# A change to a kernel

A Trainium2 kernel in raw Bass for eight cores. Each change is traced through the code before it is run; then its result is given, and at the end why.

## The inputs

From the reference program:

~~~python
D_MODEL = 1024
BATCH = 4
SEQ = 8192
DEPTH = 2
CHUNK = 64
Q_BLOCK = 128
FOX_HEADS = 8
FOX_HEAD_DIM = 64
FOX_WIDTH = FOX_HEADS * FOX_HEAD_DIM
CONV_WIDTH = 512
CONV_K = 3
EVEN_IN = 3 * FOX_WIDTH + FOX_HEADS + 3 * CONV_WIDTH
EVEN_MIX = FOX_WIDTH + CONV_WIDTH
GMLP_BLOCK = 128
GMLP_GROUPS = 8
GMLP_WIDTH = D_MODEL
GMLP_GROUP_DIM = GMLP_WIDTH // GMLP_GROUPS
FFN_HIDDEN = -(-8 * D_MODEL // (3 * 256)) * 256
ALPHA = (2.0 * DEPTH) ** 0.25
BETA = (8.0 * DEPTH) ** -0.25
N_EVEN = (DEPTH + 1) // 2
N_ODD = DEPTH // 2
LN_EPS = 1e-5
kernel_name = "fox_shortconv_gmlp_deepnorm_trunk"
def setup_inputs(seed: int = 0) -> dict:
    key = jax.random.key(seed)
    ks = jax.random.split(key, 20)
    nrm = jax.random.normal
    f32 = jnp.float32
    return {
        "x": nrm(ks[0], (BATCH, SEQ, D_MODEL), f32),
        "even_w_in": nrm(ks[1], (N_EVEN, D_MODEL, EVEN_IN), f32) * D_MODEL ** -0.5,
        "even_b_f": jax.random.uniform(ks[2], (N_EVEN, FOX_HEADS), f32, 1.0, 5.0),
        "even_conv_w": nrm(ks[3], (N_EVEN, CONV_K, CONV_WIDTH), f32) * CONV_K ** -0.5,
        "even_w_out": nrm(ks[4], (N_EVEN, EVEN_MIX, D_MODEL), f32) * (EVEN_MIX ** -0.5 * BETA),
        "odd_w_in": nrm(ks[5], (N_ODD, D_MODEL, 2 * GMLP_WIDTH), f32) * D_MODEL ** -0.5,
        "odd_v_ln_g": 1.0 + 0.1 * nrm(ks[6], (N_ODD, GMLP_WIDTH), f32),
        "odd_v_ln_b": 0.1 * nrm(ks[7], (N_ODD, GMLP_WIDTH), f32),
        "odd_w_s": nrm(ks[8], (N_ODD, GMLP_GROUPS, GMLP_BLOCK, GMLP_BLOCK), f32) * GMLP_BLOCK ** -0.5,
        "odd_b_s": 1.0 + 0.1 * nrm(ks[9], (N_ODD, GMLP_GROUPS, GMLP_BLOCK), f32),
        "odd_w_out": nrm(ks[10], (N_ODD, GMLP_WIDTH, D_MODEL), f32) * (GMLP_WIDTH ** -0.5 * BETA),
        "mix_ln_g": 1.0 + 0.1 * nrm(ks[11], (DEPTH, D_MODEL), f32),
        "mix_ln_b": 0.1 * nrm(ks[12], (DEPTH, D_MODEL), f32),
        "ffn_w_in": nrm(ks[13], (DEPTH, D_MODEL, 2 * FFN_HIDDEN), f32) * D_MODEL ** -0.5,
        "ffn_w_out": nrm(ks[14], (DEPTH, FFN_HIDDEN, D_MODEL), f32) * (FFN_HIDDEN ** -0.5 * BETA),
        "ffn_ln_g": 1.0 + 0.1 * nrm(ks[15], (DEPTH, D_MODEL), f32),
        "ffn_ln_b": 0.1 * nrm(ks[16], (DEPTH, D_MODEL), f32),
    }
~~~

## The kernel

This version passes the check below. Parts that the changes do not touch are left out, as marked.

~~~python
import numpy as np
from contextlib import ExitStack
import concourse.bass as bass
import concourse.mybir as mybir
from concourse.bass_utils import run_bass_kernel_spmd
F32 = mybir.dt.float32
BF16 = mybir.dt.bfloat16
AF = mybir.ActivationFunctionType
ALU = mybir.AluOpType
D = 1024
KC = 8
SEQ = 8192
NOWN = 4096
H = 8
# ... lines 15 to 19 left out
ENGS = ['pe', 'act', 'dve', 'pool', 'sp']
# ... lines 21 to 23 left out
class Tile:
    def __init__(self, S, ap, lo, hi, name):
# ... lines 26 to 31 left out
        S.tiles.append(self)
    def k(self, *sub):
        return ('T', self.id) + sub
    def f3(self, d1, d2):
        return self.f[:, 0:d1 * d2].rearrange("p (a b) -> p a b", a=d1, b=d2)
    def b3(self, d1, d2):
        return self.b[:, 0:d1 * d2].rearrange("p (a b) -> p a b", a=d1, b=d2)
class Sched:
# ... lines 40 to 46 left out
    def claim(self, key, deps):
        t = self.tiles[key[1]]
        t.keys.add(key)
        for o in self.tiles:
            if o is t or o.hi <= t.lo or o.lo >= t.hi or not o.keys:
                continue
            o.dead = True
            for k in o.keys:
                w = self.last_writer.get(k)
                if w is not None:
# ... lines 57 to 63 left out
    def add(self, eng, fns, reads=(), writes=(), dkey=None):
# ... lines 65 to 69 left out
        op.is_dma = dkey is not None
# ... lines 71 to 86 left out
        for k in writes:
# ... lines 88 to 90 left out
            if w is not None:
# ... lines 92 to 98 left out
        deps.pop(id(op), None)
        op.deps = list(deps.values())
        for r in reads:
            rd = self.readers.setdefault(r, {'eng': {}, 'dma': []})
            if op.is_dma:
                rd['dma'].append(op)
# ... lines 105 to 110 left out
        self.ops[eng].append(op)
        return op
    def emit(self, stack):
# ... lines 114 to 137 left out
        def run_engine(e, eng):
            waited = {}
            for op in self.ops[e]:
# ... lines 141 to 161 left out
                if (not op.is_dma) and op.sig is not None:
                    ins.then_inc(eng_sems[op.sig[0]], 1)
            if e == 'sp':
# ... lines 165 to 180 left out
        def _(eng):
            run_engine('sp', eng)
# ... lines 183 to 185 left out
NSEG = 5
AHEAD = 3
XT0 = 1488
R0 = XT0 + 16384
def build():
# ... lines 191 to 202 left out
    w_in0 = din("w_in0", [D, 3080])
# ... lines 204 to 219 left out
    KT_s = scratch("KT_s", [H, 70, SEQ], BF16)
    KC_s = scratch("KC_s", [3, 8, 64, 128], BF16)
    QC_s = scratch("QC_s", [3, 8, 64, 128], BF16)
    V_s = scratch("V_s", [H, 8, 128, 8, 128], BF16)
# ... lines 224 to 230 left out
    with st:
        arena = st.enter_context(nc.sbuf_tensor("arena", [128, AW], F32))
        bpairs = [st.enter_context(nc.psum_tensor(f"bpair{i}", [128, 1024], F32)) for i in range(4)]
        banks = [bpairs[i // 2][:, (i % 2) * 512:(i % 2 + 1) * 512] for i in range(8)]
        S = Sched(nc)
        rot = {'n': 0, 'set': list(range(8))}
        def nb():
# ... lines 238 to 255 left out
        lnscr = [dict(st=C.t(12, 'st', 2), mv=C.t(2, 'mv', 2), ve=C.t(1, 've', 2), rs=C.t(1, 'rs', 2), nb=C.t(1, 'nb', 2)) for _ in range(8)]
# ... lines 257 to 267 left out
        A = Area(XT0, XT0 + 4 * 2048)
# ... lines 269 to 274 left out
        A = Area(R0, R0 + 14848)
        kseg = [A.t(512, 'kseg') for _ in range(NSEG)]
        vseg = [A.t(512, 'vseg') for _ in range(NSEG)]
# ... lines 278 to 282 left out
        A = Area(R0 + 14848, AW)
# ... lines 284 to 295 left out
        Wbch = [A.t(768, 'Wbch') for _ in range(8)]
        xvst = [Tile(S, arena, Wbch[0].lo + i * 1024, Wbch[0].lo + (i + 1) * 1024, 'xvst') for i in range(4)]
        xkst = [Tile(S, arena, Wbch[0].lo + 4096 + i * 256, Wbch[0].lo + 4352 + i * 256, 'xkst') for i in range(8)]
# ... lines 299 to 305 left out
        A = Area(R0 + 14848, R0 + 29696)
# ... lines 307 to 312 left out
        RB = R0
        W1s = [[Tile(S, arena, RB + 32256 + i * 1024, RB + 32256 + (i + 1) * 1024, 'W1r') for i in range(3)] for _ in range(2)]
        gbv = Tile(S, arena, RB + 34304, RB + 35328, 'gbv')
        def ffn_areas():
            A = Area(RB, RB + 11264)
            W2 = [A.t(512, 'W2') for _ in range(NJ)]
            A = Area(RB + 11264, RB + 16896)
            aTt = [A.t(2816, 'aTt') for _ in range(2)]
            A = Area(RB + 16896, RB + 24064)
# ... lines 322 to 324 left out
            A = Area(RB + 29696, RB + 32256)
            sg = [A.t(256, 'sg') for _ in range(2)]
            ast = [A.t(512, 'ast') for _ in range(4)]
            return dict(W2=W2, aTt=aTt, Z=Z, xb=xb, gb=gb, sg=sg, ast=ast)
        F0 = ffn_areas()
        Wuv = [Tile(S, arena, RB + 24064 + i * 1024, RB + 24064 + (i + 1) * 1024, 'Wuv') for i in range(8)]
        A = Area(RB, RB + 16896)
# ... lines 332 to 335 left out
        vs = [A.t(1024, 'vs') for _ in range(3)]
        wsT = A.t(512, 'wsT')
        xb3 = [A.t(512, 'xb3') for _ in range(2)]
        vln = [Tile(S, arena, RB + 22016 + i * 512, RB + 22016 + (i + 1) * 512, 'vln') for i in range(4)]
# ... lines 340 to 343 left out
        def ld(tile_key, dst, src, dk, eng='sp', extra=()):
            S.add(eng, lambda e: e.dma_start(out=dst, in_=src), reads=extra, writes=[tile_key], dkey=dk)
        def w_load(tl, src, dk, after=()):
            n = src.shape[1]
            S.add('pool', lambda e: e.dma_start(out=tl.b[:, 0:n], in_=src), reads=list(after), writes=[tl.k()], dkey=dk)
        def xo_keys(t):
            return [XO[t].k(k) for k in range(8)] if t == 0 else [XO[t].k()]
        def xo_load(t, after=()):
            S.add('pool', lambda e: e.dma_start(out=XO[t].b3(8, 512), in_=xTown[t]), reads=list(after), writes=[XO[t].k()], dkey=('xo', t % 4))
        def xth_load(t):
            S.add('pool', lambda e: e.dma_start(out=xth.b3(8, 512), in_=xToth[t]), writes=[xth.k()], dkey='xth')
        for k in range(8):
            if k % 2 == 0:
                S.add('pool', lambda e, k=k: e.dma_start(out=XO[0].b3(8, 512)[:, k:k + 2, :], in_=xTown[0, :, k:k + 2, :]),
                      writes=[XO[0].k(k), XO[0].k(k + 1)], dkey=('xo0', k))
            w_load(Wkv[k], w_in0[k * 128:(k + 1) * 128, 512:1536], ('wkv', k))
        S.add('dve', lambda e: e.memset(Wf.f, 0.0), writes=[Wf.k()])
        ld(Wf.k(), Wf.b3(8, 8), w_in0[:, 1536:1544].rearrange("(k p) n -> p k n", p=128), 'c2', 'pool')
        xth_load(0)
        for k in range(8):
            w_load(Wq[k], w_in0[k * 128:(k + 1) * 128, 0:512], ('wq', k % 4))
# ... lines 365 to 374 left out
        for v_ in vring:
            vo = v_.b3(8, 256).rearrange("p (h two) (b c) -> p h two b c", two=2, c=128)
# ... lines 377 to 380 left out
        S.add('sp', [lambda e, r=r: e.dma_start(out=KT_s[:, 67 + r, :], in_=onesrow.b[0:8, :]) for r in range(3)],
              reads=[onesrow.k()], writes=[('KTo',)], dkey='c15')
        segs = [(qt, h, u) for qt in range(8) for h in range(H) for u in range(qt + 1)]
        def load_seg(n):
            qt, h, u = segs[n]
            sl = n % NSEG
            S.add('sp', lambda e: e.dma_start(out=kseg[sl].b[0:70, :], in_=KT_s[h, :, u * 1024:(u + 1) * 1024]),
                  reads=[('KTd', u, 0, h // 2), ('KTd', u, 1, h // 2), ('KTc', u), ('KTo',)], writes=[kseg[sl].k()], dkey=('sgK', sl))
            S.add('sp', lambda e: e.dma_start(out=vseg[sl].b, in_=V_s[h, u].rearrange("p b c -> p (b c)")),
                  reads=[('Vd', u, ab, i) for ab in range(2) for i in range(2)], writes=[vseg[sl].k()], dkey=('sgV', sl))
# ... lines 391 to 394 left out
        def group(lhs, rhs, reads, rows=128):
            for k0 in range(0, KC, CH):
                yield CH
                if k0 == 0:
                    bk, bkk = nb()
                S.add('pe', [mm(bk[0:rows, :], lhs(kc), rhs(kc), kc == 0, kc == 7) for kc in range(k0, k0 + CH)], reads=reads, writes=[bkk])
                grp['open'] = k0 + CH < KC
            return bk, bkk
        def k_evict(t, ab, hp, bk, bkk):
            ks = kring[cnt['k'] % 16] if cnt['k'] < 24 else kst[cnt['k'] % 8]
# ... lines 405 to 411 stand in the diff
            bb = cnt['v'] % 2
            cnt['v'] += 1
            vo = vt.b3(8, 256).rearrange("p (h two) (b c) -> p h two b c", two=2, c=128)
            vp = bk.rearrange("p (h two c) -> p h two c", h=4, two=2)
            S.add('act', [lambda e: e.copy(out=vo[:, :, 0, bb, 0:64], in_=vp[:, :, 0, :]),
                          lambda e: e.copy(out=vo[:, :, 1, bb, 64:128], in_=vp[:, :, 1, :])],
# ... lines 418 to 424 stand in the diff
        def f_group(t, ab):
            x3, xk = src_of(t, ab)
            fs = fst[cnt['f'] % 2]
            cnt['f'] += 1
            hx = 2 * t + ab
            fb, fbk = yield from group(lambda kc: Wf.b[:, kc * 8:kc * 8 + 72], lambda kc: x3[:, kc, :], xk + [Wf.k()], 72)
            S.add('dve', lambda e: e.tensor_scalar(out=fs.f[0:8, :], in0=fb[0:8, :], scalar1=bft.f[0:8, 0:1], scalar2=None, op0=ALU.add),
                  reads=[fbk, bft.k()], writes=[fs.k()])
            S.add('sp', lambda e: e.dma_start(out=f_s[t, :, ab * 512:(ab + 1) * 512], in_=fs.f[0:8, :]), reads=[fs.k()], writes=[('f_s', hx)], dkey=('fst', fs.lo))
        def k_groups(t, ab):
            x3, xk = src_of(t, ab)
            for hp in range(4):
                bk, bkk = yield from group(lambda kc: Wkv[kc].b[:, hp * 128:(hp + 1) * 128], lambda kc: x3[:, kc, :], xk + [w.k() for w in Wkv])
                k_evict(t, ab, hp, bk, bkk)
# ... lines 439 to 443 left out
        def q_groups(t):
            x3, xk = src_of(t, 0)
            qs = qsl[t % 2]
            q3 = qs.b3(8, 512)
            assert t < 2 or att['qt'] > t - 2
            for hp in range(4):
                bk, bkk = yield from group(lambda kc: Wq[kc].b[:, hp * 128:(hp + 1) * 128], lambda kc: x3[:, kc, :], xk + [w.k() for w in Wq])
                for o in range(2):
                    S.add('dve', lambda e, bk=bk, o=o, hp=hp: e.tensor_scalar(out=q3[0:64, 2 * hp + o, :], in0=bk[o * 64:(o + 1) * 64, :], scalar1=0.125, scalar2=None, op0=ALU.mult),
                          reads=[bkk], writes=[qs.k(2 * hp + o)])
        def gates_load(t):
            f = f64[t % 2]
            S.add('sp', lambda e: e.dma_start(out=f.f[0:64, :], in_=f_s[t].rearrange("h (b c) -> (h b) c", c=128)),
                  reads=[('f_s', 2 * t), ('f_s', 2 * t + 1)], writes=[f.k()], dkey=('f64', t % 2))
        def gates_a(t):
            f, c = f64[t % 2], cs[t % 2]
            S.add('act', lambda e: e.activation(out=f.f[0:64, :], in_=f.f[0:64, :], func=AF.Exp, scale=-1.0), reads=[f.k()], writes=[f.k()])
            S.add('act', lambda e: e.activation(out=f.f[0:64, :], in_=f.f[0:64, :], func=AF.Ln, bias=1.0, scale=1.0), reads=[f.k()], writes=[f.k()])
            S.add('dve', lambda e: e.tensor_tensor_scan(out=c.f[0:64, :], data0=onesf.f[0:64, :], data1=f.f[0:64, :], initial=0.0, op0=ALU.mult, op1=ALU.add),
                  reads=[f.k(), onesf.k()], writes=[c.k()])
        def gates_b(t):
            c, kp, qp = cs[t % 2], kparts[t % 2], qparts[t % 2]
            o3 = ordm.f[0:64, :].rearrange("p (m q) -> p m q", m=2)
            bk, bkk = nb()
# ... lines 468 to 471 left out
            k3, q3 = kp.b3(3, 128), qp.b3(3, 128)
# ... lines 473 to 476 left out
            S.add('dve', lambda e: e.tensor_scalar(out=q3[0:64, :, :], in0=k3[0:64, :, :], scalar1=-1.0, scalar2=None, op0=ALU.mult), reads=[kp.k(r) for r in range(3)], writes=[qp.k()])
            S.add('sp', lambda e: e.dma_start(out=KC_s[:, t].rearrange("r p c -> p r c"), in_=k3[0:64]), reads=[kp.k(r) for r in range(3)], writes=[('KC', t)], dkey=('kc', t % 2))
            S.add('sp', lambda e: e.dma_start(out=QC_s[:, t].rearrange("r p c -> p r c"), in_=q3[0:64]), reads=[qp.k()], writes=[('QC', t)], dkey=('qc', t % 2))
            S.add('sp', [lambda e, r=r: e.dma_start(out=KT_s[:, 64 + r, t * 1024:(t + 1) * 1024], in_=KC_s[r, t].rearrange("(h b) c -> h (b c)", b=8)) for r in range(3)],
                  reads=[('KC', t)], writes=[('KTc', t)], dkey=('kcc', t % 2))
        def gates_c(t):
            qs = qsl[t % 2]
            assert t < 2 or att['qt'] > t - 2
            S.add('sp', lambda e: e.dma_start(out=qs.b3(8, 512)[67:70, :, :], in_=QC_s[:, t].rearrange("r (h two b) c -> r h two (b c)", two=2, b=4)[:, :, 0, :]),
                  reads=[('QC', t)], writes=[qs.k('c')], dkey=('qsc', t % 2))
        def proj(t):
            if t == 0:
                x3 = XO[0].b3(8, 512)
                kb = [nb() for _ in range(4)]
                vb = [nb() for _ in range(4)]
                for kc in range(KC):
                    for hp in range(4):
                        S.add('pe', [mm(kb[hp][0], Wkv[kc].b[:, hp * 128:(hp + 1) * 128], x3[:, kc, :], kc == 0, kc == 7)], reads=[XO[0].k(kc), Wkv[kc].k()], writes=[kb[hp][1]])
                    for b in range(4):
                        S.add('pe', [mm(vb[b][0], x3[:, kc, b * 128:(b + 1) * 128], Wkv[kc].b[:, 512:1024], kc == 0, kc == 7)], reads=[XO[0].k(kc), Wkv[kc].k()], writes=[vb[b][1]])
                for i in range(4):
                    k_evict(0, 0, i, *kb[i])
                    v_evict(0, 0, i, *vb[i])
            own_first = t < 4
# ... lines 501 to 506 stand in the diff
                        yield from v_groups(t, 0)
                        yield 1
# ... lines 509 to 517 stand in the diff
                        gates_load(t)
                else:
                    yield from f_group(t, 1)
                    if own_first:
                        gates_load(t)
                    yield from k_groups(t, 1)
                    yield from v_groups(t, 1)
                    if t + 1 < 8:
# ... lines 526 to 532 left out
        def drain(n):
            while deferred and n > 0:
                deferred.pop(0)[1]()
                n -= 1
        def drain_tag(tag):
            while any(d[0] == tag for d in deferred):
                deferred.pop(0)[1]()
        def halo():
            for cc in range(4):
                for (off_, nm) in ((512, 'c'), (1024, 'h')):
                    yield 1
                    bx, bxk = nb()
                    S.add('pe', [mm(bx[:, 0:64], Wbch[kc].b[:, off_ + cc * 128:off_ + (cc + 1) * 128], xhT.b3(8, 64)[:, kc, :], kc == 0, kc == 7) for kc in range(KC)],
                          reads=[xhT.k()] + [w.k() for w in Wbch], writes=[bxk])
                    if nm == 'c':
                        S.add('act', lambda e, bx=bx: e.copy(out=chl.f[:, 0:64], in_=bx[:, 0:64]), reads=[bxk], writes=[chl.k()])
                    else:
                        S.add('dve', lambda e, bx=bx, cc=cc: e.tensor_tensor(out=zhalo.f3(4, 64)[:, cc, :], in0=bx[:, 0:64], in1=chl.f[:, 0:64], op=ALU.mult),
                              reads=[bxk, chl.k()], writes=[zhalo.k(cc)])
        def conv(t, ccs=(0, 1, 2, 3), hooks=None):
            x3, xk = src_of(t, 0)
            wk = [w.k() for w in Wbch]
            cs_ = cst[t % 2]
            for cc in ccs:
# ... lines 557 to 564 left out
                bc, bck = yield from group(lambda kc: Wbch[kc].b[:, 512 + cc * 128:512 + (cc + 1) * 128], rhs, xk + wk)
                S.add('act', lambda e, bc=bc, i=i: e.copy(out=ctm[i].f, in_=bc), reads=[bck], writes=[ctm[i].k()])
                bb, bbk = yield from group(lambda kc: Wbch[kc].b[:, cc * 128:(cc + 1) * 128], rhs, xk + wk)
# ... lines 568 to 570 left out
                bh, bhk = yield from group(lambda kc: Wbch[kc].b[:, 1024 + cc * 128:1024 + (cc + 1) * 128], rhs, xk + wk)
                S.add('dve', lambda e, bh=bh, z3=z3, i=i: e.tensor_tensor(out=z3[:, :, 2:130], in0=bh.rearrange("p (b t) -> p b t", b=4),
                                                                          in1=ctm[i].f.rearrange("p (b t) -> p b t", b=4), op=ALU.mult),
# ... lines 574 to 576 left out
                def tap0(cc=cc, i=i, y3=y3, z3=z3, zk=zk):
                    S.add('dve', lambda e: e.tensor_scalar(out=y3, in0=z3[:, :, 0:128], scalar1=cw.f[:, cc * 3:cc * 3 + 1], scalar2=None, op0=ALU.mult), reads=zk, writes=[ytm[i].k()])
                def tap(kk, cc=cc, i=i, y3=y3, z3=z3, zk=zk):
                    S.add('dve', lambda e: e.scalar_tensor_tensor(out=y3, in0=z3[:, :, kk:kk + 128], scalar=cw.f[:, cc * 3 + kk:cc * 3 + kk + 1], in1=y3, op0=ALU.mult, op1=ALU.add),
                          reads=zk + [ytm[i].k()], writes=[ytm[i].k()])
                def gate(cc=cc, i=i):
                    S.add('dve', lambda e: e.tensor_tensor(out=cs_.b3(4, 512)[:, cc, :], in0=btm[i].f, in1=ytm[i].f, op=ALU.mult), reads=[btm[i].k(), ytm[i].k()], writes=[cs_.k(cc)])
                    if cc == 3:
                        S.add('sp', lambda e: e.dma_start(out=mixT_s[512:1024, t * 512:(t + 1) * 512].rearrange("(c p) t -> p c t", p=128), in_=cs_.b3(4, 512)),
                              reads=[cs_.k(c) for c in range(4)], writes=[('mixc', t)], dkey=('cst', t % 2))
                for fn in (tap0, lambda tap=tap: tap(1), lambda tap=tap: tap(2), gate):
                    deferred.append((tag, fn))
            if ccs[-1] == 3 and t + 4 < 8:
                xo_load(t + 4)
        def stats(z, zk, step=0, sc=None):
            if step < 2:
                sc = lnscr[ln_ctr[0] % 8]
                ln_ctr[0] += 1
            stt, mv, ve, rs = sc['st'], sc['mv'], sc['ve'], sc['rs']
            if step < 2:
                S.add('dve', lambda e: e.bn_stats(out=stt.f[:, 0:6], in_=z[:, 0:512]), reads=[zk], writes=[stt.k(0)])
            if step == 1:
                return sc
            S.add('dve', lambda e: e.bn_stats(out=stt.f[:, 6:12], in_=z[:, 512:1024]), reads=[zk], writes=[stt.k(1)])
            S.add('dve', lambda e: e.bn_aggr(out=mv.f[:, 0:2], in_=stt.f[:, 0:12]), reads=[stt.k(0), stt.k(1)], writes=[mv.k()])
            S.add('dve', lambda e: e.tensor_scalar(out=ve.f[:, 0:1], in0=mv.f[:, 1:2], scalar1=EPS, scalar2=None, op0=ALU.add), reads=[mv.k()], writes=[ve.k()])
            S.add('pool', lambda e: e.tensor_tensor(out=rs.f[:, 0:1], in0=ve.f[:, 0:1], in1=mhalf.f[:, 0:1], op=ALU.pow), reads=[ve.k(), mhalf.k()], writes=[rs.k()])
            return sc
        class LNOut:
            def __init__(self, Z, xb, gb, res_s, res_key, out_s, out_key, XTd, lag):
# ... lines 607 to 609 left out
                self.pend = []
                self.stores = []
                self.nl = 0
            def load(self):
                g = self.nl
                if g >= 32:
                    return
                self.nl += 1
                z = self.Z[g % len(self.Z)]
                rk = [] if self.res_key is None else [(self.res_key, g)]
                S.add('sp', lambda e: e.dma_start(out=z.f, in_=self.res_s[g * 128:(g + 1) * 128, :]), reads=rk, writes=[z.k()], dkey=('Zl', z.lo))
            def half(self, g, hf, bk, bkk):
                z = self.Z[g % len(self.Z)]
                S.add('dve', lambda e: e.scalar_tensor_tensor(out=z.f[:, hf * 512:(hf + 1) * 512], in0=z.f[:, hf * 512:(hf + 1) * 512], scalar=ALPHA, in1=bk,
                                                              op0=ALU.mult, op1=ALU.add), reads=[bkk, z.k()], writes=[z.k()])
            def post(self, g):
                for p in self.pieces(g):
                    p()
            def pieces(self, g):
                z = self.Z[g % len(self.Z)]
                sc = {}
                return [lambda: sc.update(stats(z.f, z.k(), 1)), lambda: stats(z.f, z.k(), 2, sc), lambda: self.gain(g, z, sc['mv']), lambda: self.bias(g, z, sc['rs'])]
            def gain(self, g, z, mv):
                S.add('dve', lambda e: e.scalar_tensor_tensor(out=z.f, in0=z.f, scalar=mv.f[:, 0:1], in1=self.gb[0].f, op0=ALU.subtract, op1=ALU.mult),
                      reads=[z.k(), mv.k(), self.gb[0].k()], writes=[z.k()])
            def bias(self, g, z, rs):
                S.add('dve', lambda e: e.scalar_tensor_tensor(out=z.f, in0=z.f, scalar=rs.f[:, 0:1], in1=self.gb[1].f, op0=ALU.mult, op1=ALU.add),
                      reads=[z.k(), rs.k(), self.gb[1].k()], writes=[z.k()])
                self.stores.append(g)
                if self.XTd is not None:
                    xb = self.xb[g % len(self.xb)]
                    S.add('pool', lambda e: e.tensor_copy(out=xb.b, in_=z.f), reads=[z.k()], writes=[xb.k()])
                    self.pend.append(g)
            def store(self):
                if self.stores:
                    g = self.stores.pop(0)
                    z = self.Z[g % len(self.Z)]
                    S.add('sp', lambda e: e.dma_start(out=self.out_s[g * 128:(g + 1) * 128, :], in_=z.f), reads=[z.k()], writes=[(self.out_key, g)], dkey=('Zs', z.lo))
            def transpose(self):
                g = self.pend.pop(0)
                t, b = g // 4, g % 4
                xb = self.xb[g % len(self.xb)]
                dst = self.XTd[t]
                S.add('sp', lambda e: e.dma_start_transpose(dst.b3(8, 512)[:, :, b * 128:(b + 1) * 128], xb.b), reads=[xb.k()], writes=[dst.k(b)], dkey=('xT', xb.lo))
            def tick(self):
                if len(self.pend) > self.lag:
                    self.transpose()
            def flush(self):
                while self.stores:
                    self.store()
                while self.pend:
                    self.transpose()
        def load_gb(gb, g_row, b_row, dk):
            S.add('sp', lambda e: e.dma_start(out=gb[0].f, in_=g_row.broadcast_to([128, D])), writes=[gb[0].k()], dkey=(dk, 0))
            S.add('sp', lambda e: e.dma_start(out=gb[1].f, in_=b_row.broadcast_to([128, D])), writes=[gb[1].k()], dkey=(dk, 1))
        ln1 = LNOut(Z0, xb0, gb0, xown, None, x1_s, 'x1', X1, 2)
        def mix_tile(t):
            return mixe[t] if t < 2 else mixt[t % 2]
        def mix_load(t):
            m = mix_tile(t)
            S.add('sp', lambda e: e.dma_start(out=m.b3(8, 512), in_=mixT_s[:, t * 512:(t + 1) * 512].rearrange("(c p) t -> p c t", p=128)),
                  reads=[('mixa', t), ('mixc', t)], writes=[m.k()], dkey=('gb1', t) if t < 2 else ('mixt', t % 2))
        def out_weights():
            for k in range(8):
                w_load(Wo0[k], w_out0[k * 128:(k + 1) * 128, :], ('wo', k % 4))
            load_gb(gb0, mix_g[0:1, :], mix_b[0:1, :], 'gb0')
            ln1.load()
# ... lines 677 to 691 left out
        def out_block(g):
            t, b = g // 4, g % 4
            m3 = mix_tile(t).b3(8, 512)
            drain_tag(('ln', (g + 1) % 3))
            ln1.load()
            for hf in range(2):
                bk, bkk = yield from group(lambda c: m3[:, c, b * 128:(b + 1) * 128], lambda c: Wo0[c].b[:, hf * 512:(hf + 1) * 512], [mix_tile(t).k()] + [w.k() for w in Wo0])
                ln1.half(g, hf, bk, bkk)
            if b == 3 and 2 <= t < 5:
                mix_load(t + 2)
# ... lines 702 to 708 stand in the diff
        def w1_load(L, j):
            w = W1s[L][j % 3]
            S.add('pool', lambda e: e.dma_start(out=w.b3(8, 256), in_=ffn_w1[L, j]), writes=[w.k()], dkey=('W1', j % 3))
        def chain(*gens):
            for g in gens:
                yield from g
        def run(gen):
            for _ in gen:
# ... lines 717 to 719 left out
        S.add('pool', lambda e: e.dma_start(out=xhT.b3(8, 64), in_=xhaloT.rearrange("(k p) t -> p k t", p=128)), writes=[xhT.k()], dkey='c5')
# ... lines 721 to 738 left out
                for g in range(28):
                    yield from out_block(g)
            return last(), 28 * 16 + 26
        steps = [(n,) + segs[n] + (i,) for n in range(len(segs)) for i in range(4)]
        NS = len(steps)
        phase_of = [0, 0, 1, 2, 3, 4, 5, 6]
        phase_steps = [0] * 7
# ... lines 746 to 754 stand in the diff
            tag = ('oc', tix % 2)
            drain_tag(tag)
            bo, bok = banks[6 + tix % 2], ('ps', 6 + tix % 2)
            os_ = ost[qt % 2].b3(4, 512)
            lo = 64 * (h % 2)
            hi = 64 - lo
            S.add('dve', lambda e: e.tensor_copy(out=o.f, in_=bo), reads=[bok], writes=[o.k()])
            def rec(i):
                S.add('dve', lambda e: e.reciprocal(out=rc.f[lo:lo + 64, i * 128:(i + 1) * 128], in_=o.f[hi:hi + 64, i * 128:(i + 1) * 128]), reads=[o.k()], writes=[rc.k(lo, i)])
            def fin():
                S.add('dve', lambda e: e.tensor_tensor(out=os_[lo:lo + 64, h // 2, :], in0=o.f[lo:lo + 64, :], in1=rc.f[lo:lo + 64, :], op=ALU.mult),
                      reads=[o.k()] + [rc.k(lo, i) for i in range(4)], writes=[ost[qt % 2].k(h)])
                if h == 7:
                    S.add('sp', lambda e: e.dma_start(out=mixT_s[0:512, qt * 512:(qt + 1) * 512].rearrange("(c p) t -> p c t", p=128), in_=os_),
                          reads=[ost[qt % 2].k(hh) for hh in range(8)], writes=[('mixa', qt)], dkey=('ost', qt % 2))
            for i in range(4):
                deferred.append((tag, lambda i=i: rec(i)))
            deferred.append((tag, fin))
        def pv(k):
            n, qt, h, u, i = steps[k]
            sl = n % NSEG
# ... lines 776 to 781 left out
            for ab in range(2):
                j = ab * 4 + i
                fns.append(mm(bo[:, c0:512], vseg[sl].b3(8, 128)[:, j, :], pT[k % 3].b3(2, 512)[:, ab, c0:512], first and ab == 0, last and ab == 1))
            S.add('pe', fns, reads=[vseg[sl].k(), pT[k % 3].k()], writes=[bok])
            if last:
                o_finish(qt, h)
        def logits(idx):
            n, qt, h, u, i = steps[idx]
            att['qt'] = qt
# ... lines 791 to 796 stand in the diff
            bpk = [('ps', 2 * (idx % 3)), ('ps', 2 * (idx % 3) + 1)]
            qs = qsl[qt % 2]
            q3 = qs.b3(8, 512)
            fns = []
            for ab in range(2):
                fns.append(mm(bp[:, ab * 512 + c0:(ab + 1) * 512], kseg[sl].b[0:70, (ab * 4 + i) * 128:(ab * 4 + i + 1) * 128],
                              q3[0:70, h, c0:512], True, not diag))
                if diag:
                    fns.append(mm(bp[:, ab * 512 + c0:ab * 512 + c0 + 128], identb.b, maskb.b[:, ab * 128:(ab + 1) * 128], False, True))
            S.add('pe', fns, reads=[kseg[sl].k(), qs.k(h), qs.k('c')] + ([identb.k(), maskb.k()] if diag else []), writes=bpk)
            S.add('act', lambda e: e.activation(out=pT[idx % 3].b3(2, 512)[:, :, c0:512],
# ... lines 808 to 816 left out
        for ph in range(7):
# ... lines 818 to 821 left out
            for _ in range(phase_steps[ph]):
# ... lines 823 to 830 left out
                else:
                    ending = at_edge(k, False)
                    while not done and (grp['open'] if ending else bal > 0):
                        r = next(fil, None)
                        if r is None:
# ... lines 836 to 850 left out
        def ffn_in(L, X, F, tail, hook):
            ctr = [0, 0]
            held = [None]
            def unit(j, t):
                w = W1s[L][j % 3]
                w3 = w.b3(8, 256)
                x3 = X[t].b3(8, 512)
                xk = [X[t].k(b) for b in range(4)]
                bg, bgk = nb()
                bu, buk = nb()
                S.add('pe', [mm(bg, w3[:, kc, 0:128], x3[:, kc, :], kc == 0, kc == 7) for kc in range(KC)], reads=xk + [w.k()], writes=[bgk])
                S.add('pe', [mm(bu, w3[:, kc, 128:256], x3[:, kc, :], kc == 0, kc == 7) for kc in range(KC)], reads=xk + [w.k()], writes=[buk])
                sgt = F['sg'][ctr[0] % 2]
# ... lines 864 to 871 left out
                S.add('dve', lambda e: e.tensor_tensor(out=at.b[:, hf * 512:(hf + 1) * 512], in0=bu, in1=sgt.b, op=ALU.mult),
                      reads=[buk, sgt.k()], writes=[at.k(hf)])
                if alone:
                    S.add('sp', lambda e: e.dma_start(out=aT_s[j * 128:(j + 1) * 128, t * 512:(t + 1) * 512], in_=at.b[:, 0:512]),
                          reads=[at.k(0)], writes=[('aT', j, t)], dkey=('ast', L, at.lo))
                elif hf == 1:
                    S.add('sp', lambda e: e.dma_start(out=aT_s[j * 128:(j + 1) * 128, (t - 1) * 512:(t + 1) * 512], in_=at.b),
# ... lines 879 to 894 left out
        def a_load(F, tt_, part):
            sl = tt_ % 2
            lo, hi = (0, JS) if part == 0 else (JS, NJ)
            a3 = F['aTt'][sl].b3(NJ, 256)
            S.add('sp', lambda e: e.dma_start(out=a3[:, lo:hi, :], in_=aT_s[lo * 128:hi * 128, tt_ * 256:(tt_ + 1) * 256].rearrange("(k p) t -> p k t", p=128)),
                  reads=[('aT', j, tt_ // 2) for j in range(lo, hi)], writes=[F['aTt'][sl].k(part)], dkey=('aTt', sl, part))
        def ffn_out(F, ln, hook):
            for tt_ in range(16):
# ... lines 903 to 906 left out
                a3 = at.b3(NJ, 256)
# ... lines 908 to 912 left out
                if tt_ == 0:
                    for p in range(2):
                        for b in range(2):
                            for hf in range(2):
                                if p == 0:
                                    held[b, hf] = nb()
                                part(*held[b, hf], b, hf, p)
                for b in range(2):
                    g = 2 * tt_ + b
                    hook(g)
                    ln.store()
                    ln.load()
                    for hf in range(2):
                        if tt_ == 0:
                            bk, bkk = held[b, hf]
                        else:
                            bk, bkk = nb()
# ... lines 930 to 932 left out
                    ln.post(g)
                    ln.tick()
        def ffn_hooks(L, F, g_row, b_row, ln, extra):
            todo = w2_loads(L, F)
            def hook(j):
                for _ in range(2):
                    if todo and j >= 1:
                        todo.pop(0)()
                if j == 12:
                    load_gb(F['gb'], g_row, b_row, ('gbf', L))
                if j >= 13 and extra:
                    extra.pop(0)()
                if j == 20:
                    ln.load()
                    ln.load()
                    a_load(F, 0, 0)
                if j == 21:
                    a_load(F, 1, 0)
            return hook
        ln2 = LNOut(F0['Z'], F0['xb'], F0['gb'], x1_s, 'x1', x2_s, 'x2', X2, 1)
        wuv_todo = [lambda k=k: S.add('pool', lambda e: e.dma_start(out=Wuv[k].b, in_=w_in1[k * 128:(k + 1) * 128, :]),
                                      writes=[Wuv[k].k()], dkey=('wuv', k % 4)) for k in range(8)]
        early = wuv_todo[0:5]
        late = wuv_todo[5:]
# ... lines 957 to 970 stand in the diff
                ld(wsTf.k(), wsTf.f, wsT_d, 'c20')
                ld(rows.k('v'), rows.f[0:1, :], vln_b, 'c21')
                ld(rows.k('s'), rows.f[32:33, :], b_s, 'c22')
        ffn_out(F0, ln2, hook_c1)
        ln2.store()
        for k in range(8):
            w_load(Wo1[k], w_out1[k * 128:(k + 1) * 128, :], ('wo', k % 4))
        load_gb(gb1, mix_g[1:2, :], mix_b[1:2, :], 'gb1')
        def spatial_consts():
            S.add('dve', lambda e: e.tensor_copy(out=wsT.b, in_=wsTf.f), reads=[wsTf.k()], writes=[wsT.k()])
            S.add('dve', lambda e: e.memset(wsT.b3(8, 128)[64:128, :, 0:64], 0.0), reads=[wsT.k()], writes=[wsT.k()])
            S.add('dve', lambda e: e.memset(bL.f, 0.0), writes=[bL.k()] + [bL.k(r) for r in range(6)])
            S.add('dve', lambda e: e.memset(bR.f, 0.0), writes=[bR.k()] + [bR.k(r) for r in range(6)])
            hi_, lo_, rh, rl = parts
            S.add('dve', lambda e: e.memset(hi_.b[64:65, :], 1.0), writes=[hi_.k('1')])
            def split(p, src, sk, hi_, lo_, sl, key):
                S.add('dve', lambda e: e.tensor_copy(out=hi_.b[p:p + 1, sl], in_=src), reads=[sk], writes=[hi_.k(key)])
                S.add('dve', lambda e: e.tensor_tensor(out=lo_.b[p:p + 1, sl], in0=src, in1=hi_.b[p:p + 1, sl], op=ALU.subtract), reads=[sk, hi_.k(key)], writes=[lo_.k(key)])
            split(0, rows.f[0:1, :], rows.k('v'), hi_, lo_, slice(0, D), 'v')
            split(32, rows.f[32:33, :], rows.k('s'), hi_, lo_, slice(0, D), 's')
            for hf in range(2):
                bk, bkk = nb()
                S.add('pe', [mm(bk, onesb.b, wsT.b[:, hf * 512:(hf + 1) * 512], True, True)], reads=[onesb.k(), wsT.k()], writes=[bkk])
                split(0, bk[0:1, :], bkk, rh, rl, slice(hf * 512, (hf + 1) * 512), hf)
            for i, (tl, r, src, p, ks) in enumerate(((bL, 4, hi_, 64, '1'), (bL, 5, hi_, 64, '1'), (bL, 0, hi_, 0, 'v'), (bL, 1, hi_, 0, 'v'), (bL, 2, lo_, 0, 'v'), (bL, 3, lo_, 0, 'v'), (bR, 4, hi_, 32, 's'), (bR, 5, lo_, 32, 's'),
                                                     (bR, 0, rh, 0, (0, 1)), (bR, 1, rl, 0, (0, 1)), (bR, 2, rh, 0, (0, 1)), (bR, 3, rl, 0, (0, 1)))):
# ... lines 997 to 1008 stand in the diff
                    bk, bkk = nb()
                    S.add('pe', [mm(bk, x3[:, kc, b * 128:(b + 1) * 128], Wuv[kc].b[:, 1024 + hf * 512:1024 + (hf + 1) * 512], kc == 0, kc == 7) for kc in range(KC)],
                          reads=[X2[t].k(b)] + [w.k() for w in Wuv], writes=[bkk])
# ... lines 1012 to 1035 stand in the diff
                    bk, bkk = nb()
                    fns = []
                    for q in range(4):
                        g = hf * 4 + q
                        fns.append(mm(bk[:, q * 128:(q + 1) * 128], bL.b[:, g * 128:(g + 1) * 128], bR.b[:, g * 128:(g + 1) * 128], True, False))
                        fns.append(mm(bk[:, q * 128:(q + 1) * 128], vln[b].b[:, g * 128:(g + 1) * 128], wsT.b3(8, 128)[:, g, :], False, True))
                    S.add('pe', fns, reads=[vln[b].k(), wsT.k()] + [x.k(r) for x in (bL, bR) for r in range(6)], writes=[bkk])
                    S.add('dve', lambda e, bk=bk, hf=hf, b=b: e.tensor_tensor(out=g3[:, hf * 4:(hf + 1) * 4, b * 128:(b + 1) * 128],
# ... lines 1044 to 1082 stand in the diff
        a_load(F1, 1, 1)
        ffn_out(F1, ln4, lambda g: None)
        ln4.flush()
        S.emit(st)
    return nc
def make_in_maps(inputs):
    f = lambda a: np.ascontiguousarray(np.asarray(a, dtype=np.float32))
    x = f(inputs["x"])
    shared = {
        "w_in0": f(inputs["even_w_in"][0]),
# ... lines 1093 to 1107 left out
    head, oth, blk = pp // 8, (pp % 8) // 4, pp % 4
# ... lines 1109 to 1115 left out
    for c in range(8):
# ... lines 1117 to 1126 left out
        order = 2 * blk + np.where(oth == 0, par, 1 - par)
# ... lines 1128 to 1131 left out
        m.update({"xTown": pack(own), "xToth": pack(other), "xown": own,
                  "xhaloT": np.ascontiguousarray(halo.reshape(64, D).T), "maskd": np.ascontiguousarray(mask), "ordd": ordm})
        in_maps.append(m)
    return in_maps
_NC = None
def kernel(**inputs):
    global _NC
    if _NC is None:
# ... lines 1140 to 1147 left out
~~~

## The check

Each version is built for the chip and then run in the instruction-level simulator with its race detector on. The run must end, and the outputs must be finite and agree with the reference within bounds. A version can fail by a data race, a semaphore race, a deadlock, NaN or inf, wrong values, a read of memory that it has not written, or a refusal by the build. The simulator fills memory that was never written with NaN and refuses most reads of bytes that still belong to an earlier tile. The race detector takes semaphore waits and drains, with what follows from them, as order. Queue order serves between TensorE's matmuls and transposes, except in the row-tile case below; on another engine it does not order a compute instruction's write after an earlier compute instruction's read, whatever the distance. It also counts as data races, when nothing orders them, two engines on one PSUM bank and 32-partition quadrant, reads included; two matmuls from different row tiles of one tiling mode into one bank and quadrant; and two Pool instructions in which different Q7 cores both read or both write the same 16 partitions, the cores being counted from each operand's start partition. A wait on an engine's compute instruction covers its earlier compute instructions. Most reads of SBUF or PSUM bytes last written under another tensor's name are refused, padding included.

## Change 1, to the kernel above

~~~diff
--- before.py
+++ after.py
@@ -405,7 +405,7 @@
             cnt['k'] += 1
             hx = 2 * t + ab
             S.add('dve', lambda e: e.tensor_copy(out=ks.b, in_=bk), reads=[bkk], writes=[ks.k()])
-            S.add('sp', lambda e: e.dma_start(out=KT_s[2 * hp:2 * hp + 2, 0:64, hx * 512:(hx + 1) * 512], in_=ks.b),
+            S.add('act' if t <= 2 else 'sp', lambda e: e.dma_start(out=KT_s[2 * hp:2 * hp + 2, 0:64, hx * 512:(hx + 1) * 512], in_=ks.b),
                   reads=[ks.k()], writes=[('KTd', t, ab, hp)], dkey=('kst', ks.lo) if ks in kst else ('row', xkst.index(ks)))
         def v_evict(t, ab, b, bk, bkk):
             vt = vring[(cnt['v'] // 2) % 6] if cnt['v'] < 24 else vst[(cnt['v'] // 2) % 2]
@@ -418,7 +418,7 @@
                   reads=[bkk, vt.k('o')], writes=[vt.k(bb)])
             if bb == 1:
                 blk = ab * 4 + b - 1
-                S.add('sp', lambda e: e.dma_start(out=V_s[:, t, :, blk:blk + 2, :].rearrange("h p b c -> p h (b c)"), in_=vt.b3(8, 256)),
+                S.add('act' if t <= 2 else 'sp', lambda e: e.dma_start(out=V_s[:, t, :, blk:blk + 2, :].rearrange("h p b c -> p h (b c)"), in_=vt.b3(8, 256)),
                       reads=[vt.k(0), vt.k(1), vt.k('o')], writes=[('Vd', t, ab, b // 2)], dkey=('vst', vt.lo) if vt in vst else ('aTt', xvst.index(vt) % 2, xvst.index(vt) // 2))
         def src_of(t, ab):
             return (XO[t].b3(8, 512), xo_keys(t)) if ab == 0 else (xth.b3(8, 512), [xth.k()])
@@ -501,6 +501,9 @@
             for part in ((0, 1) if own_first else (1, 0)):
                 if part == 0:
                     if t > 0:
+                        if t == 2:
+                            for n in range(AHEAD):
+                                load_seg(n)
                         yield from f_group(t, 0)
                         yield from k_groups(t, 0)
                         gates_a(t - 1)
@@ -509,9 +512,6 @@
                         gates_b(t - 1)
                         if t <= 2:
                             gates_c(t - 1)
-                        if t == 2:
-                            for n in range(AHEAD):
-                                load_seg(n)
                     else:
                         yield from f_group(t, 0)
                     if not own_first:
@@ -702,7 +702,7 @@
             p = ln1.pieces(g)
             for fn in p[:3] + [lambda: (p[3](), ln1.store())]:
                 deferred.append((('ln', g % 3), fn))
-            if g >= 2:
+            if 2 <= g < 28 or g >= 30:
                 yield 1
                 drain_tag(('ln', (g - 2) % 3))
                 ln1.transpose()
@@ -746,9 +746,6 @@
         for stp in steps:
             phase_steps[phase_of[stp[1]]] += 1
         LA = 2
-        landed = [kseg[AHEAD - 1].k(), vseg[AHEAD - 1].k()]
-        for k in range(8):
-            w_load(Wbch[k], w_in0[k * 128:(k + 1) * 128, 1544:3080], ('wb', k % 4), landed)
         def o_finish(qt, h):
             tix = qt * 8 + h
             o = oc[tix % 2]
@@ -791,6 +788,9 @@
             sl = n % NSEG
             if i == 0 and n + AHEAD < len(segs):
                 load_seg(n + AHEAD)
+                if n < 8:
+                    sg = (n + AHEAD) % NSEG
+                    w_load(Wbch[n], w_in0[n * 128:(n + 1) * 128, 1544:3080], ('wb', n % 4), [kseg[sg].k(), vseg[sg].k()])
             diag = u == qt
             c0 = i * 128 if diag else 0
             bp = bpairs[idx % 3]
@@ -957,14 +957,14 @@
         def last_out(g):
             run(out_block(g))
             drain(99)
-        tail0 = {jt: (lambda i=i: last_out(28 + i)) for i, jt in enumerate([(0, 4), (0, 5), (0, 6), (1, 0)])}
-        tail0.update({(1, 3): ln1.transpose, (1, 5): ln1.transpose})
+        tail0 = {jt: (lambda i=i: last_out(28 + i)) for i, jt in enumerate([(0, 6), (1, 0), (1, 1), (1, 2)])}
+        tail0.update({(0, 2): ln1.transpose, (0, 3): ln1.transpose, (1, 4): ln1.transpose, (1, 5): ln1.transpose})
         ffn_in(0, X1, F0, tail0, ffn_hooks(0, F0, ffn_g[0:1, :], ffn_b[0:1, :], ln2, early))
         assert not ln1.pend and not ln1.stores
         a_load(F0, 0, 1)
         a_load(F0, 1, 1)
         def hook_c1(g):
-            if g >= 2 and late:
+            if g >= 6 and late:
                 late.pop(0)()
             if g == 16:
                 ld(gbv.k(), gbv.f, vln_g[0:1, :].broadcast_to([128, D]), 'gbv')
@@ -997,12 +997,35 @@
                 S.add('sp', lambda e, tl=tl, r=r, src=src, p=p: e.dma_start(out=tl.b[r:r + 1, :], in_=src.b[p:p + 1, :]),
                       reads=[src.k(x) for x in ks], writes=[tl.k(r)], dkey=('row', i))
         ln3 = LNOut(F0['Z'], F0['xb'] + xb3, gb1, x2_s, 'x2', x3_s, 'x3', X3, 3)
-        ln3.load()
-        ln3.load()
+        for _ in range(4):
+            ln3.load()
         u3 = uT.f3(8, 512)
         g3 = gst.b3(8, 512)
+        held3 = []
+        def fin_a(g):
+            p = ln3.pieces(g)
+            for fn in p[:3]:
+                fn()
+            held3.append(p[3])
+        def fin_b():
+            held3.pop(0)()
+            ln3.store()
+            ln3.load()
+            if len(ln3.pend) > 1:
+                ln3.transpose()
+        def v_norm_a(b):
+            v = vs[b % 3]
+            return (b, v, stats(v.f, v.k()))
+        def v_norm_b(b, v, sc):
+            mv, rs, nbt = sc['mv'], sc['rs'], sc['nb']
+            S.add('dve', lambda e: e.tensor_scalar(out=nbt.f[:, 0:1], in0=mv.f[:, 0:1], scalar1=-1.0, scalar2=rs.f[:, 0:1], op0=ALU.mult, op1=ALU.mult),
+                  reads=[mv.k(), rs.k()], writes=[nbt.k()])
+            S.add('act', lambda e: e.activation(out=v.f, in_=v.f, func=AF.Identity, bias=nbt.f[:, 0:1], scale=rs.f[:, 0:1]),
+                  reads=[v.k(), rs.k(), nbt.k()], writes=[v.k()])
+            S.add('pool', lambda e: e.tensor_tensor(out=vln[b].b, in0=v.f, in1=gbv.f, op=ALU.mult), reads=[v.k(), gbv.k()], writes=[vln[b].k()])
         def g_v(t):
             x3 = X2[t].b3(8, 512)
+            g0 = 4 * (t - 2)
             for b in range(4):
                 v = vs[b % 3]
                 for hf in range(2):
@@ -1012,24 +1035,29 @@
                     S.add('act', lambda e, bk=bk, hf=hf, v=v: e.activation(out=v.f[:, hf * 512:(hf + 1) * 512], in_=bk, func=AF.Gelu), reads=[bkk], writes=[v.k()])
                 if ln2.pend and b == 2:
                     ln2.transpose()
-                sc = stats(v.f, v.k())
-                mv, rs, nbt = sc['mv'], sc['rs'], sc['nb']
-                S.add('dve', lambda e, mv=mv, rs=rs, nbt=nbt: e.tensor_scalar(out=nbt.f[:, 0:1], in0=mv.f[:, 0:1], scalar1=-1.0, scalar2=rs.f[:, 0:1], op0=ALU.mult, op1=ALU.mult),
-                      reads=[mv.k(), rs.k()], writes=[nbt.k()])
-                S.add('act', lambda e, v=v, rs=rs, nbt=nbt: e.activation(out=v.f, in_=v.f, func=AF.Identity, bias=nbt.f[:, 0:1], scale=rs.f[:, 0:1]),
-                      reads=[v.k(), rs.k(), nbt.k()], writes=[v.k()])
-                S.add('pool', lambda e, v=v, b=b: e.tensor_tensor(out=vln[b].b, in0=v.f, in1=gbv.f, op=ALU.mult), reads=[v.k(), gbv.k()], writes=[vln[b].k()])
-        def g_u(t):
+                if b == 0 and t >= 2:
+                    fin_a(g0 + 2)
+                if b >= 1:
+                    vn = v_norm_a(b - 1)
+                    if t >= 2:
+                        if b == 2:
+                            fin_a(g0 + 3)
+                        else:
+                            fin_b()
+                    v_norm_b(*vn)
+            return v_norm_a(3)
+        def g_u(t, cs_):
             x3 = X2[t].b3(8, 512)
-            for c in range(8):
+            for c in cs_:
                 bk, bkk = nb()
                 S.add('pe', [mm(bk, Wuv[kc].b[:, c * 128:(c + 1) * 128], x3[:, kc, :], kc == 0, kc == 7) for kc in range(KC)],
                       reads=[X2[t].k(b) for b in range(4)] + [w.k() for w in Wuv], writes=[bkk])
                 S.add('act', lambda e, bk=bk, c=c: e.activation(out=u3[:, c, :], in_=bk, func=AF.Gelu), reads=[bkk], writes=[uT.k(c)])
-                if c % 2 == 1 and ln3.pend:
-                    ln3.transpose()
-                if t == 0 and c == 3:
-                    spatial_consts()
+                if t >= 1:
+                    if c in (1, 4):
+                        fin_a(4 * (t - 1) + c // 3)
+                    if c in (2, 5):
+                        fin_b()
         def g_spatial(t):
             for b in range(4):
                 for hf in range(2):
@@ -1044,39 +1072,46 @@
                                                                               in0=bk.rearrange("p (q t) -> p q t", q=4),
                                                                               in1=u3[:, hf * 4:(hf + 1) * 4, b * 128:(b + 1) * 128], op=ALU.mult),
                           reads=[bkk] + [uT.k(hf * 4 + q) for q in range(4)], writes=[gst.k(b, hf)])
-        def g_out(t):
+        def g_out(t, vn):
             for b in range(4):
                 g = 4 * t + b
-                ln3.store()
-                ln3.load()
+                if t == 7 and b < 3:
+                    if b:
+                        fin_b()
+                    if b < 2:
+                        fin_a(26 + b)
                 for hf in range(2):
                     bk, bkk = nb()
                     S.add('pe', [mm(bk, g3[:, c, b * 128:(b + 1) * 128], Wo1[c].b[:, hf * 512:(hf + 1) * 512], c == 0, c == 7) for c in range(KC)],
                           reads=[gst.k(b, 0), gst.k(b, 1)] + [w.k() for w in Wo1], writes=[bkk])
                     ln3.half(g, hf, bk, bkk)
-                if b > 0:
-                    ln3.post(g - 1)
-                if b == 3:
-                    ln3.post(g)
-        for t in range(9):
-            if t < 8:
-                g_v(t)
+                if b == 0 and vn is not None:
+                    v_norm_b(*vn)
+        g_u(0, range(4))
+        v_norm_b(*g_v(0))
+        spatial_consts()
+        g_u(0, range(4, 8))
+        g_spatial(0)
+        for t in range(1, 8):
+            vn = g_v(t)
             if t == 7:
                 w1_load(1, 0)
                 w1_load(1, 1)
-            if t >= 1:
-                g_out(t - 1)
-            if t < 8:
-                g_u(t)
-                g_spatial(t)
+            g_out(t - 1, vn)
+            g_u(t, range(8))
+            g_spatial(t)
+        g_out(7, None)
+        rest3 = []
+        for i in range(28, 32):
+            rest3 += [lambda i=i: fin_a(i), fin_b]
         ln4 = LNOut(F1['Z'], F1['xb'], F1['gb'], x3_s, 'x3', out, 'out', None, 1)
         def tail_step():
-            if ln3.stores:
-                ln3.store()
-            if ln3.pend:
+            if rest3:
+                rest3.pop(0)()
+            elif ln3.pend:
                 ln3.transpose()
-        tail1 = {(0, t): tail_step for t in range(2, 7)}
-        tail1.update({(1, t): tail_step for t in range(1, 4)})
+        tail1 = {(0, t): tail_step for t in range(0, 7)}
+        tail1.update({(1, t): tail_step for t in range(0, 5)})
         ffn_in(1, X3, F1, tail1, ffn_hooks(1, F1, ffn_g[1:2, :], ffn_b[1:2, :], ln4, []))
         assert not ln3.pend and not ln3.stores
         a_load(F1, 0, 1)
~~~

### Trace

1. The hunks in order.
 a. `k_evict`: the store to `KT_s` is issued from `act` for t ≤ 2; dkeys `('kst', lo)` and `('row', i)` are unchanged.
 b. `v_evict`: the same for `V_s`; dkeys `('vst', lo)` and `('aTt', i, j)`.
 c. `load_seg(0..2)` moves to the start of part 0 of `proj(2)`; `kseg`/`vseg` slots 0–2.
 d. `out_block`: no transpose at g = 28, 29.
 e. The `Wbch` loads move into `logits`, one per n < 8.
 f. `tail0` is reordered; the `late` Wuv loads start at g ≥ 6.
 g. `ln3` preloads four Z tiles; new `fin_a`, `fin_b`, `v_norm_a`, `v_norm_b`; `vs[b % 3]`, `vln`, `lnscr`.
 h. `g_u`, `g_out` and the main loop are reordered; `spatial_consts` moves; `tail1` has 12 steps.

2. Hunks a, b. Is `act` a legal issuer? Source and destination are both BF16, with no cast; the Trainium skill, "DMA: Bandwidth & Descriptors", names SP and ACT as the two HWDGE issuers. `reads=[ks.k()]` and `reads=[vt.k(0), ...]` remain. Can one dkey semaphore now be fed from two queues at once? `('kst', lo)` belongs to one buffer. An `sp` store at t = 3 follows the DVE copy into that buffer, which waits for the earlier store. `('row', i)` and `('aTt', ...)` are reused from `sp` only after the attention. How `emit` numbers DMA semaphores is left out.

3. Hunk c. Are the reads of `load_seg` written already? `segs[0..2]` are (0, h, 0), h = 0..2. They read `KTd`/`Vd` of t = 0 (`proj(0)`), `('KTo',)` and `('KTc', 0)`, which `gates_b(0)` adds in `proj(1)`. All are added before `proj(2)` starts, so the dependencies are recorded.

4. Hunk e. `Wbch` aliases `xvst` and `xkst`. `kring` serves while `cnt['k'] < 24` and `vring` while `cnt['v'] < 24`; at eight evictions per t that is t = 0..2. The old loads stood after those projections, and `logits` runs later, so `claim` still sees every alias key. Steps n = 0..7 are the 32 steps of qt = 0, with `phase_of[0] = 0`. Do `halo` or `conv` read `Wbch` before n = 7 is added? The phase fillers (lines 721–738) are left out. The dkey `('wb', n % 4)` carries n and n + 4 on different tiles, as the removed loop did, now 16 steps apart.

5. Hunks d, f, the ln1 transposes. `out_block(g)` transposes g−2 for g = 2..27, so 0..25; 26 and 27 stay pending. Unit order: (0,2) transposes 26, (0,3) 27, (0,6) runs block 28, (1,0) 29, (1,1) 30 with transpose 28, (1,2) 31 with transpose 29, (1,4) 30, (1,5) 31. That is 32, so `assert not ln1.pend` holds. `unit(0,6)` reads `X1[6].k(0..3)`, g = 24..27, all added by (0,3). The old keys already stop at (0,6) and fill `X1[7]` up to (1,5), which shows (0,7) runs after those. Is an `xb0` slot overwritten while pending? Pending sets are {26,27}, {28}, {28,29}, then inside block 30 the transpose precedes `drain(99)`, giving {29,30}, {30,31}. Never more than two, which two slots carry. Whether the final drain of phase 6 precedes (0,2) lies in lines 836–850, left out.

6. `late`. Three loads at g = 6, 7, 8, all before `g_u(0)` reads `Wuv`.

7. Hunk h, first trip. `g_u(0, range(4))` now precedes `g_v(0)` and reads `X2[0]`, transposed early in `ffn_out`. The pending ln2 transpose (g = 31, lag 1) goes at `g_v(0)`, b = 2, long before `g_v(7)`. `spatial_consts()` still precedes `g_spatial(0)`.

8. `vs` rotation. In `g_v(t)`: b = 0 writes `vs[0]`; b = 1 writes `vs[1]` and normalises `vs[0]` into `vln[0]`; b = 3 rewrites `vs[0]` after that. `v_norm_a(3)` takes `vs[0]`; `v_norm_b` follows in `g_out(t-1)` at b = 0, before `g_spatial(t)` reads `vln[3]` and before `g_v(t+1)` rewrites `vs[0]`. The captured names are arguments or locals of the function, so late binding does no harm.

9. `lnscr` has eight entries. Between `v_norm_a(2)` and `v_norm_b` `fin_b` allocates none; at b = 2 `fin_a` allocates one. Between `fin_a(g)` and its `fin_b` at most one other `stats` allocates. No entry is reused while live.

10. Pairing. `g_u(t)`: c = 1 gives `fin_a(4(t−1))`, c = 4 gives 4//3 = 1, hence +1, each followed by `fin_b`. `g_v(t)`, t ≥ 2: `fin_a(g0+2)` at b = 0, `fin_b` at b = 1, `fin_a(g0+3)` at b = 2, `fin_b` at b = 3. t = 7 finishes 22, 23, then 24, 25; `g_out(7)` finishes 26, 27; `rest3` finishes 28..31. Each follows its `half`. `held3` is never empty at a pop.

11. Is each Z tile loaded before `half`? After finishing 0..g the loads reach g+4. `g_out(0)` needs 0..3: the four preloads. `g_u(1)` finishes 0, 1 (loads 4, 5); `g_v(2)` finishes 2, 3 (loads 6, 7); `g_out(1)` needs 4..7. `g_out(6)` needs 24..27, reached by finishing 23. `g_out(7)`: 28 and 29 come from `g_u(7)`; `fin_b` at b = 1 loads 30 and at b = 2 loads 31, each before its use. Load g+4 is added after the store of g, so four slots suffice. The Z area is 24064 − 16896 = 7168 words.

12. Does the area for Z collide with `vln`? `vln` spans RB+22016 to RB+24064, leaving 5120 words below it. Four Z tiles of 1024 words take 4096, ending at RB+20992, with 1024 for two `xb` tiles of 512: exactly 22016. Five Z tiles would also end there. Lines 322–324 that fix the count and order are left out. The old code ran loads 0..5 by `g_out(0)` b = 3, so Z rotates below `vln` in either layout, and four live tiles fit both.

13. ln3 transposes. `fin_b` transposes when `len(ln3.pend) > 1`, leaving one pending; `xb` has at least three slots. After `g_out(7)` g = 27 is pending. Tail steps (0,0)..(0,6) run `fin_a(28)`, `fin_b`, and so on; the `fin_b` at (0,1) transposes 27, before `unit(0,6)` reads `X3[6]`. (1,0) is `fin_b` of 31, transposing 30; (1,1) transposes 31. The old tail reached (1,3), so (0,7) is late enough. Both assertions hold. All transposes remain on `sp`, one stream, which satisfies the same skill page.

14. Aliases in the tail. `gb1` and Z are now read through (1,0) of `ffn_in(1)`, and `xb3` through (1,1). Are they claimed earlier by F1 tiles? W2 loads start at j ≥ 1, `sg` and `ast` at j = 0 in RB+29696..32256, the `Wuv` area. `gain(31)` at (0,6) and `bias(31)` at (1,0) read `gb1`; `W2` covers RB..RB+11264. The position of `gb1` (lines 332–335) and the order of `hook(1)` against tail (1,0) are left out.

15. Weighing. No printed line gives a certain fault. Among the open points, by order met: the `act`-issued stores in `emit`, `Wbch` against the unseen fillers, and `gb1` against the W2 loads. The riskiest new printed access is `ln3.half(31)` on a Z tile with only four loads ahead; the `ln3.load()` in `fin_b` at b = 2 of `g_out(7)` closes it. The forecast is a pass.

Verdict before the run: it passes the check (chance of passing: 66 in 100).

### Result

The version failed with a semaphore race.

~~~text
SemaphoreRace: SP (I-34704) waits for semaphore $174 d_70 >= 16, which can be met by Pool (I-33341) (incremented it to 16) and also by Pool (I-33362) (incremented it to 32): on hardware the wait may pass after either.
~~~

## Trying a fix

SP's wait for 16 on d_70 can be met by two Pool DMAs. d_70 is likely `('wb', 0)`: `Wbch[0]` (I-33341) raises it to 16, `Wbch[4]` (I-33362) to 32. `w_load` lists `kseg[sg]` and `vseg[sg]` as reads, so the load at n = 0 reads slot 3. `load_seg(8)`, added at n = 5, refills slot 3 and waits for that reader. `Wbch[4]` was added at n = 4, ordered neither after that wait nor after the first 16. Segments 9, 10 and 11 repeat this with n = 1, 2 and 3. The removed loop made all eight loads read one slot, so its refill needed 32. The repair can order each second increment after the first; reading `Wbch[n - 4]` does so for all four pairs without more semaphores.

~~~diff
--- before.py
+++ after.py
@@ -791,5 +791,5 @@
                 if n < 8:
                     sg = (n + AHEAD) % NSEG
-                    w_load(Wbch[n], w_in0[n * 128:(n + 1) * 128, 1544:3080], ('wb', n % 4), [kseg[sg].k(), vseg[sg].k()])
+                    w_load(Wbch[n], w_in0[n * 128:(n + 1) * 128, 1544:3080], ('wb', n % 4), [kseg[sg].k(), vseg[sg].k()] + ([Wbch[n - 4].k()] if n >= 4 else []))
             diag = u == qt
             c0 = i * 128 if diag else 0
~~~

Pool now waits for the first load's 16 before it issues the second load on each `wb` semaphore, so SP's wait for 16 is safe for all four pairs. The new dependency points to an earlier Pool DMA, so it closes no cycle, and it takes no space or semaphore. What remains is a second fault behind the first, in the `act` stores or the reordered ln3 work; their printed dependencies look complete. Chance of passing: 80 in 100.

The patched version passed the check.

The run confirms that ordering the second increment after the first on the `wb` semaphores removes the report, though the patched version was not run on a chip. The patch adds a dependency only to the `wb` loads, so the passing run bears out that `d_70` is one of the four `wb` semaphores. That it is `('wb', 0)` and not another of the four rests on left-out numbering. The patch cures the ambiguity with a real Pool wait. It gives up the overlap of `Wbch[n]` and `Wbch[n + 4]`, which one semaphore per load would keep. No run tested the other hunks alone.

## Why change 1 failed

For a wait for at least a count, an uncounted increment is safe when it is ordered after the wait or after the increments that the wait counted. That agrees with the Trainium skill, "DMA: Bandwidth & Descriptors": with two DMAs in flight on one semaphore, the later one can fill the count. Before the change, the common `landed` list kept any segment refill from waiting on half of a pair.

The reported wait guards a read that is declared only for ordering: the `Wbch` load copies from `w_in0` and touches no byte of the segment slot, so a refill that starts early overwrites nothing that the load needs. `halo` and `conv` read all eight `Wbch` tiles, so they need both loads of each pair. Likely only the checker objects, and the patch then removes no wrong result on a chip; neither version was run on one.

The trace in hindsight. Step 4 went wrong. It saw the shared semaphore and closed it with "The dkey `('wb', n % 4)` carries n and n + 4 on different tiles, as the removed loop did, now 16 steps apart." It assumed two things without checking: that distance in issue order separates two DMAs, and that the set of waiters was unchanged. Listing who waits on each `wb` semaphore, and at what value, would have exposed the wait at 16.

Step 15 inherited the error: its list of open points omits the `wb` semaphores, and it calls `ln3.half(31)` the riskiest new printed access. The counts in steps 5 and 10 to 13 hold on recount. The trace named no second fault. Step 15's open points (the `act` stores, the fillers, `gb1`) stand unchanged in the patched version, which passed with them.

To carry over. When DMA loads that share a completion semaphore are moved or given different dependency lists, list every instruction that waits on each one, including later writers of tiles named only for ordering. For each wait at an intermediate count, it is enough that every increment it does not count is ordered after that wait, or after the increments that it does count.
